# A change to a kernel

A Trainium2 kernel in Tile. Each change is traced through the code before it is run; then its result is given, and at the end why.

## The inputs

From the reference program:

~~~python
D_MODEL = 2048
BATCH = 1
SEQ = 256
DEPTH = 1
SSM_HEAD_DIM = 64
SSM_HEADS = D_MODEL // SSM_HEAD_DIM
D_SSM = SSM_HEADS * SSM_HEAD_DIM
SSM_GROUPS = 8
HEADS_PER_GROUP = SSM_HEADS // SSM_GROUPS
D_STATE = 128
CONV_WIDTH = 4
SSD_CHUNK = 128
D_XBC = D_SSM + 2 * SSM_GROUPS * D_STATE
ATT_HEAD_DIM = 128
ATT_HEADS = D_MODEL // ATT_HEAD_DIM
D_ATT = ATT_HEADS * ATT_HEAD_DIM
DILATION_PAIRS = ((128, 1), (512, 4), (2048, 16))
ATT_BLOCK = 128
D_MIX = D_SSM + D_ATT
IN_SPLITS = (D_SSM,
             D_SSM + D_XBC,
             D_SSM + D_XBC + SSM_HEADS,
             D_SSM + D_XBC + SSM_HEADS + D_ATT,
             D_SSM + D_XBC + SSM_HEADS + 2 * D_ATT)
D_IN_PROJ = D_SSM + D_XBC + SSM_HEADS + 3 * D_ATT
D_FF = 4 * D_MODEL
EPS = 1e-6
kernel_name = "hymba_ssd_dilated_swa_sqrelu"
_drawn_inputs = setup_inputs
def setup_inputs(seed: int = 0) -> dict:
    key = jax.random.key(seed)
    ks = jax.random.split(key, 16)
    L = DEPTH
    def gain(k, n):
        return 1.0 + 0.1 * jax.random.normal(k, (L, n), jnp.float32)
    dt0 = jnp.exp(jax.random.uniform(ks[5], (L, SSM_HEADS), jnp.float32,
                                     math.log(1e-3), math.log(1e-1)))
    dt_bias = dt0 + jnp.log(-jnp.expm1(-dt0))
    return {
        "x": jax.random.normal(ks[0], (BATCH, SEQ, D_MODEL), jnp.float32),
        "norm_mix_pre": gain(ks[1], D_MODEL),
        "w_in": jax.random.normal(ks[2], (L, D_MODEL, D_IN_PROJ), jnp.float32) * D_MODEL ** -0.5,
        "conv_w": jax.random.normal(ks[3], (L, CONV_WIDTH, D_XBC), jnp.float32) * CONV_WIDTH ** -0.5,
        "conv_b": 0.01 * jax.random.normal(ks[4], (L, D_XBC), jnp.float32),
        "dt_bias": dt_bias,
        "a_log": jnp.log(jax.random.uniform(ks[6], (L, SSM_HEADS), jnp.float32, 1.0, 16.0)),
        "d_skip": gain(ks[7], SSM_HEADS),
        "ssm_norm_w": gain(ks[8], D_SSM),
        "w_out": jax.random.normal(ks[9], (L, D_MIX, D_MODEL), jnp.float32) * D_MIX ** -0.5,
        "norm_mix_post": gain(ks[10], D_MODEL),
        "norm_mlp_pre": gain(ks[11], D_MODEL),
        "w_up": jax.random.normal(ks[12], (L, D_MODEL, D_FF), jnp.float32) * D_MODEL ** -0.5,
        "w_down": jax.random.normal(ks[13], (L, D_FF, D_MODEL), jnp.float32) * D_FF ** -0.5,
        "norm_mlp_post": gain(ks[14], D_MODEL),
    }
def setup_inputs(seed=0):
    import zlib
    import numpy as np
    out = dict(_drawn_inputs(seed))
    spreads = {}
    factors = {'conv_b': 5.587}
    for name, (base, spread) in spreads.items():
        noise = np.random.default_rng([zlib.crc32(name.encode()), seed]).standard_normal(out[name].shape)
        drawn = base * np.exp(spread * noise) if base else spread * noise
        out[name] = __import__('jax').numpy.asarray(drawn.astype(out[name].dtype))
    for name, factor in factors.items():
        out[name] = (out[name] * factor).astype(out[name].dtype)
    return out
~~~

## The kernel

This version passes the check below. Parts that the changes do not touch are left out, as marked.

~~~python
from collections import deque
from contextlib import ExitStack, contextmanager
import numpy as np
import concourse.bass as bass
import concourse.tile as tile
from concourse import mybir
from concourse._compat import with_exitstack
F32 = mybir.dt.float32
F32R = mybir.dt.float32r
BF16 = mybir.dt.bfloat16
U16 = mybir.dt.uint16
AF = mybir.ActivationFunctionType
ALU = mybir.AluOpType
P = 128
S = 256
D = 2048
NT = S // P
NK = D // P
DSSM = 2048
NG = 8
HPG = 4
HD = 64
NST = 128
NH = 16
DH = 128
DFF = 8192
EPS = 1e-6
COL_Z = 0
COL_X = DSSM
COL_B = COL_X + DSSM
COL_C = COL_B + NG * NST
COL_DT = COL_C + NG * NST
COL_Q = COL_DT + 32
COL_K = COL_Q + NH * DH
COL_V = COL_K + NH * DH
NB = 512
KB = 2
EARLY = 5
MASKED = -1.0e30
PAIRS = ((128, 1), (512, 4), (2048, 16))
AHEAD = 1_000_000
BUFS = 5
RAWS = 4
LAG_DOWN = 3
WARM = 6
STAY = 4
SUMS = 10
FINE = 6
FIRST = 3
UP_SEVENS = (1, 3, 4, 6)
V_SEVENS = (1, 3, 5, 6)
QK_SEVENS = (1, 3, 5, 6)
PAIRS_AHEAD = 4
# ... lines 54 to 60 left out
    def ln_count(q, k):
        d = q[:, None] - k[None, :]
        n = sum(((d >= 0) & (d <= w) & (d % r == 0)).astype(np.int64) for w, r in PAIRS)
        return np.where(n > 0, np.log(np.maximum(n, 1)), MASKED)
# ... lines 65 to 68 left out
def hymba_layer(ctx: ExitStack, tc: tile.TileContext, x, norm_mix_pre, w_in, conv_w, conv_b, dt_bias, a_log,
# ... lines 70 to 75 left out
    cp = ctx.enter_context(tc.tile_pool(name="cp", bufs=1))
    edge = ctx.enter_context(tc.tile_pool(name="edge", bufs=1, side="right"))
    edge.tile([P, 120], F32, name="edge_r")
    wp = ctx.enter_context(tc.tile_pool(name="wp", bufs=1))
    big = ctx.enter_context(tc.tile_pool(name="big", bufs=1))
    pacc = ctx.enter_context(tc.tile_pool(name="pacc", bufs=6, space=bass.MemoryType.PSUM))
    psm = ctx.enter_context(tc.tile_pool(name="psm", bufs=2, space=bass.MemoryType.PSUM))
    dram = ctx.enter_context(tc.tile_pool(name="dram", bufs=1, space=bass.MemoryType.DRAM))
    us = []
    def new_u():
        a, b, c = (big.tile([P, n, 2, S], F32R, name=name)
                   for n, name in ((SUMS, "ua"), (KB, "ub"), (NK - SUMS - KB, "uc")))
        us[:] = [(a, k) for k in range(SUMS)] + [(b, k) for k in range(KB)] + [(c, k) for k in range(NK - SUMS - KB)]
    def u(k):
        t, i = us[k]
        return t[:, i]
    new_u()
    sh = big.tile([P, NK, S], F32R, name="sh")
    sl = big.tile([P, NK, S], F32R, name="sl")
    att = {}
    def part(k):
        if k < NK:
            return sh, sl, k
        i, r = divmod(k - NK, NK // 2)
        return (*att[i], r)
    mid = ExitStack()
    fp = mid.enter_context(tc.tile_pool(name="fp", bufs=1))
    ident = cp.tile([P, P], F32, name="ident")
    cst = fp.tile([P, consts.shape[1] - P], F32, name="cst")
# ... lines 105 to 108 left out
    ones = cp.tile([P, P], F32, name="ones")
    half = cp.tile([P, 16], F32, name="half")
    cp.tile([P, 80], F32, name="edge_l")
    def bank():
        return pacc.tile([P, NB], F32, name="acc")
    def psmall():
        return psm.tile([P, NB], F32, name="ps")
    def rsqrt_mean(dst, sums, n):
        m = cp.tile(list(sums.shape), F32, name="rm", bufs=2)
        nc.vector.tensor_scalar(m, sums, 1.0 / n, EPS, op0=ALU.mult, op1=ALU.add)
        nc.gpsimd.tensor_tensor(dst, m, half[:, :sums.shape[1]], op=ALU.pow)
    def split(hi, lo, src, scale=None):
        if scale is None:
            return (nc.scalar.activation(hi, src, AF.Copy),
                    nc.vector.tensor_tensor(lo, src, hi.bitcast(F32), op=ALU.subtract))
        return (nc.scalar.activation(hi, src, AF.Copy, scale=scale),
                nc.vector.scalar_tensor_tensor(lo, src, scale, hi.bitcast(F32), op0=ALU.mult, op1=ALU.subtract))
    def fetch(src, k0, c0, step=KB, into=None, pair=None):
        raw = wp.tile([P, KB, NB], F32, name="raw", bufs=RAWS) if into is None else into
        if pair is not None:
            nc.sync.dma_start(raw[:, 0], pair)
            loaded[:] = [nc.sync.dma_start(raw[:, 1], src[(k0 + 1) * P:(k0 + 2) * P, c0:c0 + NB])]
            return raw
        for j in range(0, KB, step):
            rs = slice((k0 + j) * P, (k0 + j + step) * P)
            loaded[:] = [nc.sync.dma_start(raw[:, j:j + step], src[rs, c0:c0 + NB].rearrange("(k p) n -> p k n", p=P))]
        return raw
    loaded = []
    def tmp():
        if "own" in room:
            room["own"].rotate(1)
            return room["own"][0]
        return hp.tile([P, NB], F32, name="r", bufs=4)
    def sum_tile():
        return room["sum"] if "own" in room else hp.tile([P, KB, NB], F32, name="e")
    room = {}
    def in_place_of_u():
        a, b = big.tile([P, SUMS, 2, S], F32R, name="ua"), big.tile([P, KB, 2, S], F32R, name="ub")
        room["sums"] = [a[:, k] for k in range(SUMS)] + [b[:, k] for k in range(KB)]
        c = big.tile([P, NK - SUMS - KB, NB], F32, name="uc")
        room["raw"] = [c[:, k:k + KB] for k in range(0, NK - SUMS - KB, KB)]
        room["turn"] = -RAWS
        room["acts"] = part
        sums_of.clear()
    def tiles_of(t, columns):
        return [t[:, :, c0:c0 + NB] for c0 in columns]
    def beside_up(raws, turn, halves=None):
        room["sums"] = [v[:, k:k + KB] for k in range(0, NK // 2, KB) for v in att[1]]
        b = hp.tile([P, NT, NB], F32, name="hb")
        room["shared"] = [[b[:, t] for t in range(NT)],
                          [hp.tile([P, NB], F32, name="wpost", bufs=2) for _ in range(NT)]]
        a = hp.tile([P, 3 * KB, NB], F32, name="ha")
        in_a = [a[:, k:k + KB] for k in range(0, 3 * KB, KB)]
        halves = in_a.pop(0) if halves is None else halves
        room["halves"] = deque(halves[:, i].bitcast(U16) for i in range(KB))
        room["raw"], room["turn"], room["acts"], room["chain"] = [*raws, *in_a], turn, act_u, True
        room["of_halves"], room["of_a"] = halves, in_a
        sums_of.clear()
    def beside_down():
        a = hp.tile([P, 3 * KB, 2, S], F32R, name="ha")
        room["sums"] = [a[:, k] for k in range(3 * KB)]
        room["raw"], room["turn"], room["acts"], room["then"] = [mws[2]], 0, part, more_beside_down
        sums_of.clear()
    def more_beside_down():
        b = hp.tile([P, KB, 2, S], F32R, name="hb")
        room["sums"] += [b[:, k] for k in range(KB)]
        room["sums"] += [hp.tile([P, 2, S], F32R, name="wpost", bufs=2) for _ in range(2)]
        m = new_mw(1, F32R)
        room["sums"] += [m[:, t].rearrange("p (b s) -> p b s", b=2) for t in range(NT)]
    def fetch_next(src, k0, c0, pair=None):
        turn = room["turn"]
        room["turn"] += 1
        n = turn % (RAWS + len(room["raw"])) - RAWS
        into = None if turn < 0 or n < 0 else room["raw"][n]
        with ExitStack() as order:
            for last in loaded if room.get("chain") else ():
                order.enter_context(tc.issue_after(last.ins))
            return fetch(src, k0, c0, into=into, pair=pair)
    def parts():
        return [wp.tile([P, KB, NB], F32R, name=n, bufs=BUFS) for n in ("hi", "lo")]
    def fetch_last(src, k0, c0):
        return fetch_next(src, k0, c0)
    product = {}
    behind = []
    line, newest = {}, {}
    @contextmanager
    def in_line():
        with ExitStack() as order:
            for last in line.values():
                order.enter_context(tc.issue_after(last.ins))
            yield
    def split_in_line(hi, lo, raw):
        with in_line():
            line["act"], line["dve"] = split(hi, lo, raw)
            newest["act"] = line["act"]
    def add_in_line(dst, a, b, op=ALU.add):
        with in_line():
            line["dve"] = nc.vector.tensor_tensor(dst, a, b, op=op)
# ... lines 207 to 209 left out
    def order_of(ks, by_seven):
        return [(k, k in by_seven) for k in ks]
    def blocks_of(n):
        return n if isinstance(n, tuple) else (n * NB, (n + 1) * NB)
    def plan(name, src, n, order, by_seven):
        orders[name, n] = order_of(order, by_seven)
        pairs.extend((src, blocks_of(n), k) for k in order if k in by_seven)
    def next_pair():
        if not pairs:
            return
        src, (ca, c), k = pairs.pop(0)
        cb = slice(c, c + NB)
        d = places[len(paired) % len(places)]
        if len(paired) < len(places):
            nc.gpsimd.dma_start(d[:, 0:1], room["pairs"])
        nc.gpsimd.dma_start(d, src[k * KB * P:(k * KB + 1) * P, cb])
        nc.gpsimd.dma_start(d, src[(k * KB + 1) * P:(k * KB + 2) * P, cb], accum_op=ALU.add)
        paired.append((src, ca, k, d))
    paired = []
    places = [dram.tile([P, NB], F32, name=f"pair{i}") for i in range(PAIRS_AHEAD + 1)]
    def pair_of(src, ca, k):
        next_pair()
        s_, c_, k_, d = paired[turn_of["pair"]]
        assert (s_ is src) and (c_, k_) == (ca, k), (c_, k_, ca, k)
        turn_of["pair"] += 1
        return d
    turn_of = {"pair": 0}
    def weights(src, k0, c0, fetch=fetch):
        with tc.high_priority(offset=AHEAD):
            raw = fetch(src, k0, c0)
            hi, lo = parts()
            if fetch is fetch_next:
                split_in_line(hi, lo, raw)
                return hi, lo
            line.clear()
            with ExitStack() as order:
                while behind:
                    order.enter_context(tc.issue_after(behind.pop().ins))
                newest["act"] = split(hi, lo, raw)[0]
        return hi, lo
    waiting = deque()
    def pump(n=1):
        for _ in range(n):
            if waiting:
                work = waiting.popleft()
                if next(work, work) is not work:
                    waiting.append(work)
    def drain():
        while waiting:
            pump()
    beside, flying = deque(), deque()
    def pump_beside():
        if not beside:
            return
        work = beside.popleft()
        with tc.issue_after(newest["act"].ins):
            next(work)
        flying.append([work, 0])
    def land_beside(steps=2):
        for one in flying:
            one[1] += 1
        if flying and flying[0][1] > steps:
            with tc.issue_after(newest["act"].ins):
                next(flying.popleft()[0], None)
        if not (beside or flying) and "then" in room:
            room.pop("then")()
    def drain_beside():
        while beside or flying:
            pump_beside()
            land_beside(0)
    def row_tile(dst, t, parts, k0, acts, begin, end, cs=slice(0, NB)):
        hi, lo = parts
        ts = slice(t * P, (t + 1) * P)
        for j in range(KB):
            a_h, a_l, r = acts(k0 * KB + j)
            nc.tensor.matmul(dst[:, cs], a_h[:, r, ts], hi[:, j, cs], start=begin and j == 0, stop=False)
            nc.tensor.matmul(dst[:, cs], a_h[:, r, ts], lo[:, j, cs], start=False, stop=False)
            product[t] = nc.tensor.matmul(dst[:, cs], a_l[:, r, ts], hi[:, j, cs], start=False, stop=end and j == KB - 1)
    def row_tiles(src, c0, ks, acc, acts, first=True, last=True, lag=0, at_end=None, pumps=1, fetch=fetch, halves=None):
        held = {}
        n = len(ks)
        for i in range(n + lag):
            if i < n:
                held[i] = weights(src, ks[i] * KB, c0, fetch)
            for t, at in ((0, i), (1, i - lag)):
# ... lines 295 to 301 left out
                else:
                    row_tile(acc[t], t, held[at], ks[at], acts, first and at == 0, last and at == n - 1)
                if at == n - 1 and at_end:
                    at_end(t, acc[t])
            pump(pumps)
    def gemm_tokens(src, c0, acts, nk, lag=0, at_end=None, pumps=1):
        acc = [bank() for _ in range(NT)]
        row_tiles(src, c0, range(nk // KB), acc, acts, True, True, lag, at_end, pumps)
        return acc
    sums_of = {}
    def sums_of_acts(k):
        if k in sums_of:
            return sums_of[k]
        places = room["sums"][2 * len(sums_of):][:2]
        h_, l_, r = room["acts"](k * KB)
        with tc.high_priority(offset=AHEAD):
            a, c = (tmp().rearrange("p (i s) -> p i s", s=P) for _ in range(2))
            ah_, al_ = (v[:, r:r + KB].bitcast(F32).rearrange("p j (t s) -> p j t s", t=NT) for v in (h_, l_))
            nc.vector.tensor_tensor(a.rearrange("p (j t) s -> p j t s", t=NT), ah_, al_, op=ALU.add)
            nc.vector.tensor_tensor(c[:, 0:2], a[:, 0::3], a[:, 1:2].to_broadcast([P, 2, P]), op=ALU.subtract)
            nc.vector.tensor_tensor(c[:, 2], a[:, 0], c[:, 1], op=ALU.add)
            nc.vector.tensor_tensor(c[:, 3], a[:, 2], c[:, 2], op=ALU.subtract)
            ch, cl = (v.rearrange("p b (t s) -> p (b t) s", t=NT) for v in places)
            split(ch, cl, c)
        sums_of[k] = ch, cl
        return ch, cl
    def seven(src, ca, cb, k, acc, more, first, last):
        ch, cl = sums_of_acts(k)
        h_, l_, r = room["acts"](k * KB)
        with tc.high_priority(offset=AHEAD):
# ... lines 332 to 345 left out
        def block(j, t):
            return tuple(v[:, r + j, t * P:(t + 1) * P] for v in (h_, l_))
        def summed(i):
            return ch[:, i], cl[:, i]
        for dst, (a_h, a_l), (hi, lo), j, own in (
# ... lines 351 to 353 left out
                (acc[2], block(1, 1), hl_t, 0, False)):
            nc.tensor.matmul(dst, a_h, hi[:, j], start=own and first, stop=False)
            nc.tensor.matmul(dst, a_h, lo[:, j], start=False, stop=False)
            nc.tensor.matmul(dst, a_l, hi[:, j], start=False, stop=own and last)
    def combine_new(dst, more):
        with tc.high_priority(offset=AHEAD):
            a, b = dst
            u = tmp()
            nc.scalar.activation(a[0], more[0], AF.Copy)
            nc.vector.tensor_tensor(u, a[0], more[2], op=ALU.subtract)
            nc.vector.tensor_tensor(a[1], more[3], u, op=ALU.add)
            nc.vector.tensor_tensor(b[0], more[1], u, op=ALU.add)
            nc.vector.tensor_tensor(b[1], more[3], b[0], op=ALU.add)
# ... lines 367 to 383 left out
    def unit(src, n, order, last, acc, more, combine, lag=0, at_end=(None, None), first=True, ending=None,
             ready=None, halves=None):
        cols = blocks_of(n)
        sevens = [k for k, by_seven in order if by_seven]
        for i, (k, by_seven) in enumerate(order):
            if i >= 2:
                pump_beside()
            if i + 1 < len(order) and order[i + 1][1]:
                sums_of_acts(order[i + 1][0])
            if by_seven:
                if k == sevens[0]:
                    drain()
                    if ready:
                        ready()
                seven(src, *cols, k, acc, more, k == sevens[0], k == sevens[-1])
            else:
                for b in range(2):
                    row_tiles(src, cols[b], [k], acc[b::2], room["acts"], first and i == 0, False,
                              fetch=fetch_next)
            land_beside()
            if k == sevens[-1]:
                drain_beside()
                combine(more)
        for b in range(2):
            if b and ending:
                ended.append(ending(cols[b], last, acc))
            else:
                row_tiles(src, cols[b], last, acc[b::2], room["acts"], False, True, lag if b else 0, at_end[b],
                          fetch=fetch_last if b else fetch_next, halves=halves if b else None)
    def features():
        return [bank().rearrange("p (b s) -> p b s", b=2) for _ in range(4)]
    def products(acc, hi, lo, k0, order):
        for f, j in order:
            nc.tensor.matmul(acc[f], hi[:, j, f * P:(f + 1) * P], u(k0 + j), start=k0 + j == 0, stop=False,
                             skip_group_check=True)
        for f, j in order:
            nc.tensor.matmul(acc[f][:, 0], lo[:, j, f * P:(f + 1) * P], u(k0 + j)[:, 0], start=False,
                             stop=k0 + j == NK - 1, skip_group_check=True)
    def gemm_features(src, c0, begun=None, pumps=(1,)):
        acc = features()
        for k0 in range(0, NK, KB):
            hi, lo = weights(src, k0, c0) if k0 or begun is None else begun
            edges = k0 in (0, NK - KB)
            for fs in [(f,) for f in range(4)] if edges else [range(4)]:
                products(acc, hi, lo, k0, [(f, j) for f in fs for j in range(KB)])
            pump(pumps[k0 // KB % len(pumps)])
        return acc
    def added(dst, acc):
        with tc.high_priority(offset=AHEAD):
            for f, a in enumerate(acc):
                nc.scalar.activation(dst[:, f], a[:, 1], AF.Copy)
                nc.vector.tensor_tensor(dst[:, f], a[:, 0], dst[:, f], op=ALU.add)
    def act_u(k):
        t, i = us[k]
        return t[:, :, 0], t[:, :, 1], i
    sq1 = cp.tile([P, NT, 4], F32, name="sq1")
    rstd = cp.tile([P, NT], F32, name="rstd")
    par = cp.tile([P, P], F32, name="par")
    cw = fp.tile([P, 4, 32], F32, name="cw")
    bias_b = fp.tile([P, 32], F32, name="bias_b")
    a_b = fp.tile([P, 32], F32, name="a_b")
    skip_b = fp.tile([P, 32], F32, name="skip_b")
# ... lines 446 to 449 left out
    xp = xp_.enter_context(tc.tile_pool(name="xp", bufs=1, side="right", reuse_waits="tile"))
    xs0 = xp.tile([P, NT, D], F32, name="xs0")
    pre = xp.tile([16, P], F32, name="pre")
    rows = xp.tile([64, P], F32, name="rows")
    crow = xp.tile([P, P], F32, name="crow")
    def warm(n):
        p = psmall()
        for _ in range(n):
            nc.tensor.matmul(p[:, 0:P], ones, ones, start=True, stop=True)
    def load_x(k0):
        cs = slice(k0 * P, (k0 + KB) * P)
        nc.sync.dma_start(xs0[:, :, cs], xt[:, :, cs])
    def load_parameters():
        for r, src in enumerate((norm_mlp_pre, ssm_norm_w)):
            nc.sync.dma_start(rows[16 * r:16 * r + 16], src[0].rearrange("(k p) -> k p", p=P))
        nc.sync.dma_start(rows[32:64], conv_b[0].rearrange("(k p) -> k p", p=P))
        nc.sync.dma_start(crow, conv_w[0].rearrange("w (k p) -> (w k) p", p=P))
        nc.sync.dma_start(cst, consts[:, P:])
        for dst, src in ((bias_b, dt_bias), (a_b, a_log), (skip_b, d_skip)):
            nc.sync.dma_start(dst, src[0].partition_broadcast(P))
    def turn_parameters():
        q = psmall()
        nc.tensor.transpose(q[:, 0:64], rows, ident[0:64, 0:64])
        nc.tensor.transpose(q[:, P:2 * P], crow, ident)
        nc.vector.tensor_copy(par[:, 16:80], q[:, 0:64])
        nc.vector.tensor_copy(cw.rearrange("p a b -> p (a b)"), q[:, P:2 * P])
    spare = [bank() for _ in range(2)]
    def turn_x(k0):
        q = [psmall() for _ in range(KB)] if k0 % (2 * KB) else spare
        for f in range(KB):
            for t in range(NT):
                ks = slice((k0 + f) * P, (k0 + f + 1) * P)
                nc.tensor.transpose(q[f][:, t * P:(t + 1) * P], xs0[:, t, ks], ident)
        return q
    def split_x(k0, q, f):
        return split(u(k0 + f)[:, 0], u(k0 + f)[:, 1], q[f][:, :S], w_pre[:, k0 + f:k0 + f + 1])
    def squares(i):
        c, t = divmod(i, NT)
        junk = xp.tile([P, NB], BF16, name="junk", bufs=2)
        nc.scalar.activation(junk, xs0[:, t, c * NB:(c + 1) * NB], AF.Square, accum_out=sq1[:, t, c:c + 1])
# ... lines 490 to 492 left out
        def load(k0):
            raws[k0] = fetch(w_in, k0, COL_B, step=1 if k0 < FINE else KB)
        def part(k0, hi, lo, js):
            split(hi[:, js], lo[:, js], raws[k0][:, js])
# ... lines 497 to 504 left out
        hi, lo = parts()
# ... lines 506 to 532 left out
    with tc.high_priority(offset=2 * AHEAD), tc.manual_schedule():
# ... lines 534 to 538 left out
        first = first_block()
# ... lines 540 to 543 left out
    sq = cp.tile([P, NT], F32, name="sq")
    nc.vector.tensor_reduce(sq, sq1, axis=mybir.AxisListType.X, op=ALU.add)
    rsqrt_mean(rstd, sq, D)
    def over_partitions(dst, col):
        p = psmall()
        for t in range(NT):
            dg = cp.tile([P, P], F32, name="dg", bufs=2)
            nc.vector.tensor_scalar(dg, ident, col[:, t:t + 1], None, op0=ALU.mult)
            nc.tensor.matmul(p[:, t * P:(t + 1) * P], ones, dg, start=True, stop=True)
        nc.vector.tensor_copy(dst, p[:, :S])
    rbc = cp.tile([P, S], F32, name="rbc")
    rbq = fp.tile([P, S], F32, name="rbq")
    mp = mid.enter_context(tc.tile_pool(name="mp", bufs=1))
    ssd = ExitStack()
    sp1 = ssd.enter_context(tc.tile_pool(name="sp1", bufs=1, side="right", reuse_waits="tile"))
    dt = fp.tile([P, NT, 32], F32, name="dt")
    dA = fp.tile([P, NT, 32], F32, name="dA")
    acs = fp.tile([P, NT, 32], F32, name="acs")
    eacs = fp.tile([P, 32], F32, name="eacs")
    toend = fp.tile([P, 32], F32, name="toend")
    acs_d = dram.tile([32, S], F32, name="acs_d")
    def steps():
        raw = sp1.tile([P, NK, 32], F32, name="raw_dt")
        nc.scalar.dma_start(raw, w_in[:, COL_DT:COL_DT + 32].rearrange("(k p) n -> p k n", p=P))
        wdt = sp1.tile([P, NK, 64], F32R, name="wdt")
        split(wdt[:, :, 0:32], wdt[:, :, 32:64], raw)
        room["pairs"] = wdt[:, 0, 32:33].bitcast(F32)
        with tc.high_priority(offset=AHEAD):
# ... lines 572 to 579 left out
        both = sp1.tile([64, S], F32, name="both")
# ... lines 581 to 585 left out
        with tc.high_priority(offset=AHEAD):
            y = sp1.tile([P, NT, 32], F32, name="dt_y")
# ... lines 588 to 590 left out
            e = sp1.tile([P, NT, 32], F32, name="dt_e")
            nc.vector.scalar_tensor_tensor(e, y, -1.0, y, op0=ALU.mult, op1=ALU.min)
            nc.scalar.activation(e, e, AF.Exp)
            r = sp1.tile([P, NT, 32], F32, name="dt_r")
            nc.vector.tensor_scalar(r, e, 2.0, None, op0=ALU.add)
            nc.vector.reciprocal(r, r)
            s = sp1.tile([P, NT, 32], F32, name="dt_s")
            nc.vector.tensor_mul(s, e, r)
            q = sp1.tile([P, NT, 32], F32, name="dt_q")
            nc.vector.tensor_mul(q, s, s)
            h = sp1.tile([P, NT, 32], F32, name="dt_h")
# ... lines 602 to 606 left out
            ea = sp1.tile([P, 32], F32, name="dt_a")
            nc.scalar.activation(ea, a_b, AF.Exp)
        yield
        with tc.high_priority(offset=AHEAD):
            for t in range(NT):
                nc.vector.scalar_tensor_tensor(dA[:, t], dt[:, t], -1.0, ea, op0=ALU.mult, op1=ALU.mult)
        for _ in range(7):
# ... lines 614 to 625 left out
        rowed = sp1.tile([32, S], F32, name="rowed")
        nc.vector.tensor_copy(rowed, p[:32, :S])
        nc.scalar.dma_start(acs_d, rowed)
    def conv_block(c0, ft0, acc=None):
        first = acc
        acc = acc or gemm_features(w_in, c0)
        dst = mp.tile([P, 4, S], F32, name="cT", bufs=5)
        for b in range(2):
            added(dst[:, 2 * b:2 * b + 2], acc[2 * b:2 * b + 2])
        if first:
            waiting.append(first_conv(dst, ft0))
        else:
            conv(dst, ft0)
        return dst
    def first_conv(dst, ft0):
        for _ in range(FIRST):
            yield
        over_partitions(rbc, rstd)
        nc.vector.tensor_scalar(rbq, rbc, DH ** -0.5, None, op0=ALU.mult)
        conv(dst, ft0)
    def conv(dst, ft0):
        for b in range(2):
            pad = sp1.tile([P, 2, S + 3], F32, name="pad", bufs=2)
# ... lines 649 to 659 left out
    def place_of_sums():
        room["sum"] = mp.tile([P, 4, S], F32, name="cT", bufs=5).rearrange("p (k f) s -> p k (f s)", k=KB)
    def own_places(tiles):
        own, total = tiles
        room["own"] = deque(own[:, t] for t in range(NT))
        room["sum"] = total
    def eight_banks():
        acc = [f() for f in (bank, psmall, bank, psmall)]
        return acc, [bank() for _ in range(2 * NT)]
    def gates(n):
        room["own"] = deque(mp.tile([P, NT, NB], F32, name="tk", bufs=3)[:, t] for t in range(NT))
# ... lines 671 to 673 left out
        gated = [mp.tile([P, NT, NB], F32, name="tk", bufs=3) for _ in range(2)]
        def end(b):
            def at_end(t, a):
                with tc.high_priority(offset=AHEAD):
                    v = gated[b][:, t]
                    nc.vector.tensor_tensor(v, a, v, op=ALU.subtract if b else ALU.add)
                    nc.scalar.activation(v, v, AF.Silu, scale=rstd[:, t:t + 1])
            return at_end
# ... lines 682 to 685 left out
    def ssd_group(sp, g, bT, cT, xT, z):
        hs = slice(HPG * g, HPG * (g + 1))
        bc = sp.tile([P, HPG, S], F32, name="bc")
# ... lines 689 to 695 left out
        cbm = sp.tile([P, NT, P], F32, name="cbm")
        nc.vector.tensor_tensor(cbm, p[:, :S].rearrange("p (c i) -> p c i", c=NT),
                                triu[:, None, :].to_broadcast([P, NT, P]), op=ALU.mult)
        bn = sp.tile([P, P], F32, name="bn")
# ... lines 700 to 704 left out
        xs = sp.tile([P, NT, HPG, HD], F32, name="xs")
        nc.scalar.activation(xs.rearrange("p c r d -> p c (r d)"), p, AF.Copy)
        xdt = sp.tile([P, NT, HPG, HD], F32, name="xdt")
        for c in range(NT):
            nc.vector.tensor_tensor(xdt[:, c], xs[:, c], dt[:, c, hs, None].to_broadcast([P, HPG, HD]), op=ALU.mult)
        xdd = sp.tile([P, HPG, HD], F32, name="xdd")
# ... lines 711 to 726 left out
        st = sp.tile([P, HPG * HD], F32, name="st")
# ... lines 728 to 730 left out
        yo = sp.tile([P, HPG, HD], F32, name="yo")
# ... lines 732 to 739 left out
        yg = sp.tile([P, NT, HPG * HD], F32, name="yg")
# ... lines 741 to 743 left out
        gs = sp.tile([P, NT], F32, name="gs")
        for c in range(NT):
            junk = sp.tile([P, HPG * HD], BF16, name="gj")
            nc.scalar.activation(junk, yg[:, c], AF.Square, accum_out=gs[:, c:c + 1])
        gr = sp.tile([P, NT], F32, name="gr")
# ... lines 749 to 757 left out
        with tc.high_priority(offset=200):
# ... lines 759 to 761 left out
    sp = ssd.enter_context(tc.tile_pool(name="sp", bufs=2, side="right", reuse_waits="tile"))
    zs = []
    for hb in range(2):
        bT = conv_block(COL_B + hb * NB, 16 + 4 * hb, first if hb == 0 else None)
        if hb == 0:
            waiting.append(steps())
        cT = conv_block(COL_C + hb * NB, 24 + 4 * hb)
        for xb in (2 * hb, 2 * hb + 1):
# ... lines 770 to 772 left out
            for j in range(2):
                g = 2 * xb + j
                waiting.append(ssd_group(sp, g, bT[:, g % 4], cT[:, g % 4], xT[:, 2 * j:2 * j + 2],
                                         zs[xb][:, :, j * 256:(j + 1) * 256]))
    def attention(ap, h, qT, kT, v):
# ... lines 778 to 785 left out
        for j, s in enumerate(pair):
            sm = ap.tile([P, 3 * P], F32, name="sm", bufs=4)
            mx = ap.tile([P, 2], F32, name="mx", bufs=4)
            den = ap.tile([P, 2], F32, name="den", bufs=4)
# ... lines 790 to 806 left out
        for j, p in enumerate(turned):
            pair[j] = ap.tile([P, 3 * P], F32, name="pT", bufs=4)
# ... lines 809 to 815 left out
        d_h, d_l, i = part(NK + h)
        split(d_h[:, i:i + 2], d_l[:, i:i + 2], o)
    def queries(c0, scale, pumps=(1,)):
        acc = gemm_features(w_in, c0, pumps=pumps)
        dst = mp.tile([P, 4, S], F32, name="cT", bufs=5)
        for b in range(2):
            d = dst[:, 2 * b:2 * b + 2]
            added(d, acc[2 * b:2 * b + 2])
            nc.vector.tensor_tensor(d, d, scale[:, None, :].to_broadcast([P, 2, S]), op=ALU.mult)
        return dst
    def keys_too(hb, pumps=(1,)):
        return queries(COL_Q + hb * NB, rbq, pumps), queries(COL_K + hb * NB, rbc, pumps)
    def sums_ahead():
        for k in V_SEVENS:
            sums_of_acts(k)
            yield
    def turned_heads(t, dst, r, p, later):
        for _ in range(later):
            yield
        with tc.issue_after(product[0].ins), tc.issue_after(product[1].ins):
            for f in range(4):
                nc.tensor.transpose(p[:, f * P:(f + 1) * P], r[:, f * P:(f + 1) * P], ident)
        nc.scalar.activation(dst[:, :, t * P:(t + 1) * P], p.rearrange("p (f s) -> p f s", f=4), AF.Copy)
    def keys_by_tokens(hb, last, acc, more):
        if hb == 1:
            rstq.append(mp.tile([P, NT], F32, name="rstq"))
            nc.vector.tensor_scalar(rstq[0], rstd, DH ** -0.5, None, op0=ALU.mult)
        rows, both = [], []
        def ready():
            rows[:] = [not_yet[1][:, t:t + NT] for t in (0, NT)]
            both.append(mp.tile([P, 4, S], F32, name="cT", bufs=5))
            both.append(mp.tile([P, 4, S], F32, name="cT", bufs=5) if hb == 1 else
                        mp.tile([P, NT, NB], F32, name="tk", bufs=3).rearrange("p t (f s) -> p (t f) s", s=S))
        def end(b):
            def at_end(t, a):
                with tc.high_priority(offset=AHEAD):
                    v = rows[b][:, t]
                    nc.vector.tensor_tensor(v, a, v, op=ALU.subtract if b else ALU.add)
                    nc.scalar.activation(v, v, AF.Copy, scale=(rstd if b else rstq[0])[:, t:t + 1])
                waiting.append(turned_heads(t, both[b], v, a, 1 - b))
            return at_end
        unit(w_in, qk_blocks[hb], orders["qk", qk_blocks[hb]], last, acc, more,
# ... lines 858 to 861 left out
    def two_values(vb, acc, more):
        values = []
        def ready():
            values[:] = [mp.tile([P, NT, NB], F32, name="tk", bufs=3) for _ in range(2)]
            if not more:
                more.extend(f() for f in (psmall, bank, psmall, bank))
        def end(b):
            def at_end(t, a):
                with tc.high_priority(offset=AHEAD):
                    v = values[b][:, t]
                    nc.vector.tensor_tensor(v, a, v, op=ALU.subtract if b else ALU.add)
                    nc.scalar.activation(v, v, AF.Copy, scale=rstd[:, t:t + 1])
            return at_end
# ... lines 875 to 878 left out
    def heads(*blocks):
        def lane(j):
            for i, (hb, qT, kT, v) in enumerate(blocks):
                if i:
                    yield
                yield from attention(ap, 4 * hb + j, qT[:, j:j + 2], kT[:, j:j + 2],
                                     v[:, :, j * DH:(j + 2) * DH].rearrange("p t (j d) -> p t j d", j=2))
        for j in (0, 2):
            waiting.append(lane(j))
    qk = [keys_too(0, (2, 1))]
    drain()
    ssd.close()
    bigr = ctx.enter_context(tc.tile_pool(name="bigr", bufs=1, side="right", reuse_waits="tile"))
    att[1] = [bigr.tile([P, NK // 2, S], F32R, name=name) for name in ("ah1", "al1")]
    not_yet = [bigr.tile([P, 2 * KB, NB], F32, name=name) for name in ("ah0", "al0")]
    tp_ = ExitStack()
    tp = tp_.enter_context(tc.tile_pool(name="tp", bufs=1, side="right", reuse_waits="tile"))
    more_raw, *of_sums = [tp.tile([P, KB, NB], F32, name=f"tp{i}") for i in range(3)]
# ... lines 897 to 899 left out
    room["raw"], room["turn"], room["acts"] = [not_yet[0][:, k:k + KB] for k in (0, KB)] + [more_raw], 0, act_u
    waiting.append(sums_ahead())
    eight = eight_banks()
    qk.append(keys_by_tokens(1, (7,), *eight))
# ... lines 904 to 907 left out
    att[0] = [bigr.tile([P, NK // 2, S], F32R, name=name) for name in ("ah0", "al0")]
    ap_ = ExitStack()
    ap = ap_.enter_context(tc.tile_pool(name="ap", bufs=2, side="right", reuse_waits="tile"))
    heads((0, *qk[0], vs[0]), (1, *qk[1], vs[1]))
    q3 = queries(COL_Q + 3 * NB, rbq, (1, 1, 0, 2, 1, 2, 2, 2))
    own_places([mp.tile([P, 4, S], F32, name="cT", bufs=5).rearrange("p (k f) s -> p k (f s)", k=KB) for _ in range(2)])
# ... lines 914 to 918 left out
    ssq = cp.tile([P, NT, 4], F32, name="ssq")
    ssh = cp.tile([P, NT, 4], F32, name="ssh")
    rm = cp.tile([P, NT], F32, name="rmix")
    rmlp = cp.tile([P, NT], F32, name="rmlp")
    rff = cp.tile([P, NT], F32, name="rff")
    def inverse_root(dst, m):
        nc.scalar.activation(m, m, AF.Sqrt)
        nc.vector.reciprocal(dst, m)
    def sums_but_last(sums, t):
        some = cp.tile([P, 1], F32, name="some", bufs=4)
        nc.vector.tensor_reduce(some, sums[:, t, 0:3], axis=mybir.AxisListType.X, op=ALU.add)
        nc.vector.tensor_scalar(some, some, D * EPS, None, op0=ALU.add)
        return some
    def scale_of(dst, sums, some, t):
        m = cp.tile([P, 1], F32, name="mean", bufs=2)
        nc.vector.tensor_scalar(m, sums[:, t, 3:4], some, 1.0 / D, op0=ALU.add, op1=ALU.mult)
        nc.gpsimd.tensor_tensor(dst[:, t:t + 1], m, half[:, 0:1], op=ALU.pow)
    def columns(n):
        return slice(n * NB, (n + 1) * NB)
    def in_mw(n):
        return [[mw_at(t, columns(n + b)) for t in range(NT)] for b in range(2)]
    def combine_onto(n, more):
        with tc.high_priority(offset=AHEAD):
            a, b = columns(n), columns(n + 1)
            u, v = tmp(), tmp()
            nc.scalar.activation(v, more[0], AF.Copy)
            nc.vector.tensor_tensor(u, v, more[2], op=ALU.subtract)
            nc.vector.tensor_tensor(mw_at(0, a), v, mw_at(0, a), op=ALU.add)
            nc.vector.tensor_tensor(mw_at(1, a), u, mw_at(1, a), op=ALU.add)
            nc.vector.tensor_tensor(mw_at(1, a), more[3], mw_at(1, a), op=ALU.add)
            nc.vector.tensor_tensor(u, more[1], u, op=ALU.add)
            nc.vector.tensor_tensor(mw_at(0, b), mw_at(0, b), u, op=ALU.subtract)
            nc.vector.tensor_tensor(u, more[3], u, op=ALU.add)
            nc.vector.tensor_tensor(mw_at(1, b), mw_at(1, b), u, op=ALU.subtract)
    def mixed(n, t, acc):
        cs = columns(n)
        nc.vector.tensor_tensor(mw_at(t, cs), acc, mw_at(t, cs), op=ALU.subtract if n % 2 else ALU.add)
        junk = hp.tile([P, NB], F32, name="junk")
        nc.scalar.activation(junk, mw_at(t, cs), AF.Square, accum_out=ssq[:, t, n:n + 1])
        nc.vector.tensor_mul(mw_at(t, cs), mw_at(t, cs), wpost[n])
    def mix_to_up(c0, ks, acc):
        up = [bank() for _ in range(NT)]
        banks, turned = [], {}
        weighed = hp.tile([P, NT, NB], F32, name="e")
        room_w = big.tile([P, SUMS, 2, S], F32R, name="ua").rearrange("p k b s -> p k (b s)")
        def tile_of(src, k, c0, at=None):
            raw = fetch(src, k * KB, c0)
            hi, lo = parts() if at is None else (room_w[:, at + KB * i:at + KB * (i + 1)] for i in range(2))
            split(hi, lo, raw)
            return hi, lo
        def out(t, i):
            row_tile(acc[1 + 2 * t], t, o[i], ks[i], part, False, i == len(ks) - 1)
        def weigh(i):
            w[i] = tile_of(w_up, i % 8, i // 8 * NB)
        def rows(t, i):
            row_tile(up[t], t, w[i], i, act_u, i == 0, i == NK // KB - 1)
        def mix(t, n):
            m = mw_at(t, columns(n))
            nc.vector.tensor_tensor(m, acc[n - 2 + 2 * t], m, op=ALU.subtract if n % 2 else ALU.add)
        def mix_square(t, n):
            junk = hp.tile([P, NB], F32, name="junk")
            nc.scalar.activation(junk, mw_at(t, columns(n)), AF.Square, accum_out=ssq[:, t, n:n + 1])
        def weight(t, n):
            nc.vector.tensor_mul(mw_at(t, columns(n)) if n == 2 else weighed[:, t], mw_at(t, columns(n)), wpost[n])
        def add(t, n):
            cs = columns(n)
            nc.vector.scalar_tensor_tensor(of_h(t, cs), weighed[:, t] if n == 3 else mw_at(t, cs), rm[:, t:t + 1],
                                           of_h(t, cs), op0=ALU.mult, op1=ALU.add)
        def turn(t, n):
            if len(banks) < 3:
                banks.append([bank() if banks else psmall() for _ in range(2)])
            p = turned[t, n] = banks[len(turned) % 3]
            for f in range(4):
                k = 4 * n + f
                nc.tensor.transpose(p[f % 2][:, f // 2 * P:(f // 2 + 1) * P], of_h(t, slice(k * P, (k + 1) * P)), ident)
        def take(t, i):
            for k in (2 * i, 2 * i + 1):
                f = k % 4
                split(*(u(k)[:, b, t * P:(t + 1) * P] for b in range(2)),
                      turned[t, k // 4][f % 2][:, f // 2 * P:(f // 2 + 1) * P], w_mlp[:, k:k + 1])
        def square(t, n):
            junk = hp.tile([P, NB], F32, name="junk")
            nc.scalar.activation(junk, of_h(t, columns(n)), AF.Square, accum_out=ssh[:, t, n:n + 1])
        o, w = {}, {}
        with tc.high_priority(offset=AHEAD), tc.manual_schedule():
# ... lines 1004 to 1100 left out
        for t in range(NT):
            waiting.append(first_hidden(t, up[t]))
        pump(NT)
        return w[8]
# ... lines 1105 to 1112 left out
    nc.scalar.activation(cp.tile([P, 1], F32, name="mean", bufs=2), att[1][1][:, NK // 2 - 1, 0:1].bitcast(F32), AF.Sqrt, scale=0.0, bias=ones[:, 0:1])
    mid.close()
    hp = ctx.enter_context(tc.tile_pool(name="hp", bufs=1, reuse_waits="tile"))
    hs = []
    def new_h(n=2):
        hs[:] = [hp.tile([P, NT, n * NB], F32, name=name) for n, name in ((3, "ha"), (1, "hb"))[:n]]
    def of_h(t, cs):
        i, c0 = divmod(cs.start, 3 * NB)
        return hs[i][:, t, c0:c0 + cs.stop - cs.start]
    mws = {}
    def new_mw(i, dt=F32):
        mws[i] = hp.tile([P, NT, NB if i else 2 * NB], dt, name=f"mw{i}")
        return mws[i]
    def mw_at(t, cs):
        i = max(0, cs.start // NB - 1)
        c0 = cs.start - (i + 1) * NB if i else cs.start
        return mws[i][:, t, c0:c0 + cs.stop - cs.start]
    hp.tile([P, S], F32, name="edge_h")
# ... lines 1131 to 1134 left out
    def load_wpost(src, n):
        wpost[n] = hp.tile([P, NB], F32, name="wpost", bufs=2)
        nc.scalar.dma_start(wpost[n], src[0][columns(n)].partition_broadcast(P))
# ... lines 1138 to 1141 left out
    more = [psmall(), bank(), psmall(), bank()]
    def whole(n):
        def at_end(t, a):
            with tc.high_priority(offset=2 * AHEAD):
                mixed(n, t, a)
        return at_end
    unit(w_out, 0, orders["out", 0], (14, 15), acc, more,
         lambda x: combine_new(in_mw(0), x), 0, (whole(0), whole(1)), first=False)
    for n in (2, 3):
        load_wpost(norm_mix_post, n)
# ... lines 1152 to 1155 left out
    def hidden(k, r):
        nc.scalar.activation(r, r, AF.Square)
        d_h, d_l, i = part(k)
        split(d_h[:, i:i + 2], d_l[:, i:i + 2], r)
    def first_hidden(t, acc):
        ts = slice(t * P, (t + 1) * P)
        r = hp.tile([P, NB], F32, name="r", bufs=4)
        nc.vector.tensor_scalar(r, acc, 0.0, rmlp[:, t:t + 1], op0=ALU.max, op1=ALU.mult)
        nc.scalar.activation(r, r, AF.Square)
        yield
        p = psmall()
        for f in range(4):
            nc.tensor.transpose(p[:, f * P:(f + 1) * P], r[:, f * P:(f + 1) * P], ident)
        split(sh[:, 0:4, ts], sl[:, 0:4, ts], p.rearrange("p (f s) -> p f s", f=4))
    unit(w_out, 2, orders["out", 2], (11, 13, 14, 15), acc, more,
         lambda x: combine_new(in_mw(2), x), ending=mix_to_up)
    begun = ended.pop()
    over_partitions(rbc, rmlp)
    h_d = dram.tile([P, NT, D], F32, name="h_d")
    by_half = []
    def add_and_square(t, acc, m, at, cs):
        added = mw_at(t, slice(3 * NB + at.start, 3 * NB + at.stop))
        nc.vector.tensor_add(added, acc[:, at], added)
        c = mw_at(t, slice(3 * NB + cs.start, 3 * NB + cs.stop))
        nc.scalar.activation(hp.tile([P, NB], F32, name="junk")[:, cs], c, AF.Square, accum_out=m)
    def first_half(acc):
        with tc.high_priority(offset=2 * AHEAD):
            m, some, both = cp.tile([P, 1], F32, name="mean", bufs=2), ssh[:, 0, 0:1], ssh[:, 0, 1:2]
            nc.vector.tensor_scalar(some, first3[1], 1.0 / D, None, op0=ALU.mult)
            add_and_square(1, acc, m, slice(0, NB), slice(0, NB // 2))
            by_half.extend((m, some, both))
    def finish(t, acc):
        with tc.high_priority(offset=(1 + t) * AHEAD):
            cs = columns(3)
            m = cp.tile([P, 1], F32, name="mean", bufs=2)
            if t:
                add_and_square(t, acc, m, slice(NB // 2, NB), slice(NB // 2, NB))
                m_a, some_a, some = by_half
                last = tmp()
                nc.vector.tensor_mul(last[:, :NB // 2], mw_at(t, slice(3 * NB, 3 * NB + NB // 2)), wpost[3][:, :NB // 2])
                nc.vector.scalar_tensor_tensor(some, m_a, 1.0 / D, some_a, op0=ALU.mult, op1=ALU.add)
                nc.vector.tensor_mul(last[:, NB // 2:], mw_at(t, slice(3 * NB + NB // 2, 4 * NB)), wpost[3][:, NB // 2:])
            else:
                some = cp.tile([P, 1], F32, name="mean", bufs=2)
                nc.vector.tensor_scalar(some, first3[t], 1.0 / D, None, op0=ALU.mult)
                add_and_square(t, acc, m, slice(0, NB), slice(0, NB))
            nc.scalar.activation(m, m, AF.Sqrt, scale=1.0 / D, bias=some)
            if not t:
                last = tmp()
                nc.vector.tensor_mul(last, mw_at(t, cs), wpost[3])
            nc.vector.reciprocal(rff[:, t:t + 1], m)
            if t:
# ... lines 1208 to 1210 left out
                dg = cp.tile([P, P], F32, name="dg", bufs=2)
                nc.scalar.activation(dg, ident, AF.Copy, scale=rff[:, t:t + 1])
                nc.tensor.matmul(p, dg, mw_at(t, columns(0)), start=False, stop=True)
                o = tmp()
                nc.scalar.activation(o, p, AF.Copy)
                nc.scalar.dma_start(ot[:, t, columns(0)], o)
            pieces = (slice(512, 768), slice(768, 1024), slice(1024, 1536), slice(1536, 2048))
# ... lines 1218 to 1221 left out
    def onto(n):
        def at_end(t, acc):
            m = mw_at(t, columns(n))
            nc.vector.tensor_tensor(m, acc, m, op=ALU.subtract if n % 2 else ALU.add)
        return at_end
    def copies(dst, src, step, blocks=range(4)):
        for n in blocks:
            for t in range(NT):
                with tc.issue_after((line.get("act") or product[1]).ins):
                    nc.scalar.dma_start(dst(t, columns(n)), src(t, columns(n)))
                if (n * NT + t + 1) % step == 0:
                    yield
    def out_of_place():
        yield from copies(in_dram, of_h, 4)
        beside_up([*tiles_of(mws[0], (0, NB)), mws[2]], -2 * RAWS, mws[1])
        for k in UP_SEVENS:
            sums_of_acts(k)
            yield
    def in_dram(t, cs):
        return h_d[:, t, cs]
    def up_end(fb, b):
        def at_end(t, acc):
            with tc.high_priority(offset=AHEAD):
                r = room["shared"][b][t]
                nc.vector.tensor_tensor(r, acc, r, op=ALU.subtract if b else ALU.add)
            beside.append(turned(t, 4 * fb, r))
        return at_end
    def turned(t, k, r):
        room["halves"].rotate(1)
        halves = room["halves"][0]
        ts = slice(t * P, (t + 1) * P)
        words = r.bitcast(U16)
        nc.scalar.activation(r, r, AF.Relu, scale=rmlp[:, t:t + 1])
        nc.scalar.activation(r, r, AF.Square)
        nc.scalar.activation(halves.rearrange("p (h n) -> p h n", h=2), words.rearrange("p (n h) -> p h n", h=2), AF.Copy)
        nc.sync.dma_start_transpose(words.rearrange("p (n s) -> p n s", s=P), halves)
        yield
        whole = hp.tile([P, NB], F32, name="junk")
        nc.scalar.activation(whole.bitcast(U16).rearrange("p (n h) -> p h n", h=2), words.rearrange("p (h n) -> p h n", h=2), AF.Copy)
        d_h, d_l, i = part(k)
        split(d_h[:, i:i + 4, ts], d_l[:, i:i + 4, ts], whole.rearrange("p (f s) -> p f s", f=4))
    def onto_new_mw(more):
        room["raw"], room["turn"] = [], 0
        new_mw(1)
        new_mw(2)
        combine_new(in_mw(2), more)
    waiting.appendleft(out_of_place())
    acc = gemm_features(w_up, NB, begun)
    for b in range(2):
        r = hp.tile([P, 2, S], F32, name="r", bufs=4)
# ... lines 1272 to 1276 left out
    for hf in range(2):
        if hf:
            beside_up([], 0)
        for fb in range(0 if hf else 2, 8, 2):
            unit(w_ups[hf], fb, orders[("up", hf), fb], (7,), acc, more,
# ... lines 1282 to 1291 left out
    def complete(n):
        def at_end(t, acc):
            m = mw_at(t, columns(n))
            nc.vector.tensor_add(m, acc, m)
            junk = hp.tile([P, NB], F32, name="junk")
            nc.scalar.activation(junk, m, AF.Square, accum_out=ssq[:, t, n:n + 1])
            nc.vector.tensor_mul(m, m, wpost[n])
            if n == 2:
                first3[t] = sums_but_last(ssq, t)
        return at_end
    in_place_of_u()
    in_u = room["raw"]
    room["raw"] = [*in_u, *room["of_a"]]
    room["chain"] = True
    def more_in_place():
        b = hp.tile([P, KB, 2, S], F32R, name="hb")
        room["sums"] += [b[:, k] for k in range(KB)]
        room["turn"] %= RAWS + len(room["raw"])
        room["raw"].append(room["of_halves"])
        for n in range(2):
            load_wpost(norm_mlp_post, n)
    room["then"] = more_in_place
    unit(w_downs[1], 0, orders[("down", 1), 0], (14, 15), acc, more,
         lambda x: combine_onto(0, x), 0, (complete(0), complete(1)))
    room["chain"] = False
    def onto_and_h(more):
        combine_onto(2, more)
        new_h()
        for n in (2, 3):
            load_wpost(norm_mlp_post, n)
        n = room["turn"] % (RAWS + len(room["raw"]))
        room["raw"], room["turn"] = in_u, min(n, RAWS + len(in_u)) % (RAWS + len(in_u))
        waiting.append(copies(of_h, in_dram, 2))
    unit(w_downs[1], 2, orders[("down", 1), 2], (7, 10, 14, 15), more, acc,
         onto_and_h, LAG_DOWN, (complete(2), finish), halves=first_half)
_INS = ['x', 'norm_mix_pre', 'w_in', 'conv_w', 'conv_b', 'dt_bias', 'a_log', 'd_skip', 'ssm_norm_w', 'w_out',
        'norm_mix_post', 'norm_mlp_pre', 'w_up', 'w_down', 'norm_mlp_post']
def kernel(**inputs):
# ... lines 1330 to 1335 left out
    for name, a in given.items():
        arrays[f"in_{name}_dram"] = a
        args.append(nc.dram_tensor(f"in_{name}_dram", a.shape, mybir.dt.from_np(a.dtype), kind="ExternalInput").ap())
    args.append(nc.dram_tensor("out_0_dram", (1, S, D), F32, kind="ExternalOutput").ap())
# ... lines 1340 to 1344 left out
~~~

## The check

Each version is built for the chip and then run in the instruction-level simulator with its race detector on. The run must end, and the outputs must be finite and agree with the reference within bounds. A version can fail by a data race, a semaphore race, a deadlock, NaN or inf, wrong values, a read of memory that it has not written, or a refusal by the build. The simulator fills memory that was never written with NaN and refuses most reads of bytes that still belong to an earlier tile. Tile gives a tile its slot at its first write; tiles of one tag take their slots in the order in which the code first writes them, while other ready work may be reordered; a deadlock over slots is found when the kernel is built.

## Change 1, to the kernel above

~~~diff
--- before.py
+++ after.py
@@ -159,15 +159,16 @@
                           [hp.tile([P, NB], F32, name="wpost", bufs=2) for _ in range(NT)]]
         a = hp.tile([P, 3 * KB, NB], F32, name="ha")
         in_a = [a[:, k:k + KB] for k in range(0, 3 * KB, KB)]
-        halves = in_a.pop(0) if halves is None else halves
-        room["halves"] = deque(halves[:, i].bitcast(U16) for i in range(KB))
+        halves = [in_a.pop(0), in_a.pop(0) if halves is None else halves]
+        room["halves"] = deque(v[:, i].bitcast(U16) for v in halves for i in range(KB))
         room["raw"], room["turn"], room["acts"], room["chain"] = [*raws, *in_a], turn, act_u, True
-        room["of_halves"], room["of_a"] = halves, in_a
+        room["of_halves"], room["of_a"], room["first"] = halves, in_a, 1
         sums_of.clear()
     def beside_down():
         a = hp.tile([P, 3 * KB, 2, S], F32R, name="ha")
         room["sums"] = [a[:, k] for k in range(3 * KB)]
         room["raw"], room["turn"], room["acts"], room["then"] = [mws[2]], 0, part, more_beside_down
+        room["first"] = 2
         sums_of.clear()
     def more_beside_down():
         b = hp.tile([P, KB, 2, S], F32R, name="hb")
@@ -386,7 +387,7 @@
         cols = blocks_of(n)
         sevens = [k for k, by_seven in order if by_seven]
         for i, (k, by_seven) in enumerate(order):
-            if i >= 2:
+            if i >= room.get("first", 0):
                 pump_beside()
             if i + 1 < len(order) and order[i + 1][1]:
                 sums_of_acts(order[i + 1][0])
@@ -1256,10 +1257,9 @@
         nc.scalar.activation(halves.rearrange("p (h n) -> p h n", h=2), words.rearrange("p (n h) -> p h n", h=2), AF.Copy)
         nc.sync.dma_start_transpose(words.rearrange("p (n s) -> p n s", s=P), halves)
         yield
-        whole = hp.tile([P, NB], F32, name="junk")
-        nc.scalar.activation(whole.bitcast(U16).rearrange("p (n h) -> p h n", h=2), words.rearrange("p (h n) -> p h n", h=2), AF.Copy)
+        nc.scalar.activation(halves.rearrange("p (n h) -> p h n", h=2), words.rearrange("p (h n) -> p h n", h=2), AF.Copy)
         d_h, d_l, i = part(k)
-        split(d_h[:, i:i + 4, ts], d_l[:, i:i + 4, ts], whole.rearrange("p (f s) -> p f s", f=4))
+        split(d_h[:, i:i + 4, ts], d_l[:, i:i + 4, ts], halves.bitcast(F32).rearrange("p (f s) -> p f s", f=4))
     def onto_new_mw(more):
         room["raw"], room["turn"] = [], 0
         new_mw(1)
@@ -1307,10 +1307,10 @@
         b = hp.tile([P, KB, 2, S], F32R, name="hb")
         room["sums"] += [b[:, k] for k in range(KB)]
         room["turn"] %= RAWS + len(room["raw"])
-        room["raw"].append(room["of_halves"])
+        room["raw"] += room["of_halves"]
         for n in range(2):
             load_wpost(norm_mlp_post, n)
-    room["then"] = more_in_place
+    room["then"], room["first"] = more_in_place, 2
     unit(w_downs[1], 0, orders[("down", 1), 0], (14, 15), acc, more,
          lambda x: combine_onto(0, x), 0, (complete(0), complete(1)))
     room["chain"] = False
~~~

### Trace

1. The hunks, in order.
   - `beside_up`: `halves` becomes a list of two [P, KB, NB] places. One is always `in_a.pop(0)` of tag "ha"; the other is the argument, or a second pop. `room["halves"]` grows from 2 to 4 U16 views, `in_a` shrinks by one, and `room["first"]` = 1.
   - `beside_down`: `room["first"]` = 2.
   - `unit`: the fixed `i >= 2` becomes `i >= room.get("first", 0)`.
   - `turned`: the "junk" tile `whole` goes. The recombined words go back into `halves`, and `split` reads `halves.bitcast(F32)`.
   - `more_in_place`: `room["raw"] += room["of_halves"]`, with `first` = 2 before the down unit.

2. Shapes. `mws[1]` is [P, NT, NB] F32 = [128, 2, 512], so `v[:, i]` is [128, 512] F32 and its bitcast is [128, 1024] U16. A slice of "ha" is [128, 2, 512], the same. `"p (n h) -> p h n"` gives [128, 2, 512] on both sides of the activation. `halves.bitcast(F32)` is [128, 512], and `"p (f s)"` with f=4 gives s=128, which matches `d_h[:, i:i + 4, ts]`. Everything is in SBUF and starts on 4 bytes. The operands are legal.

3. Can the recombination overwrite data that the transpose still reads? `dma_start_transpose(words..., halves)` reads `halves` and writes `words`; the new activation reads `words` and writes `halves`. Its read follows the transpose's write, and Tile waits for the full DMA completion on that edge, which covers the transpose's read of `halves` as well. No race there.

4. Could a later job reuse a view before an earlier one has landed? Each job uses `halves` as scratch only within its two phases. Phase one ends with data in `words`, and phase two starts from `words`. A rotation collision would add waits and not change values. The values of `r` live in `room["shared"]`, four places, one per (b, t), and `drain_beside()` at the last seven empties the jobs before the unit's `at_end` calls write them again.

5. The ring of `raw` places. In the first half, `beside_up([*tiles_of(mws[0], (0, NB)), mws[2]], -2 * RAWS, mws[1])` had 3 + 3 = 6 places and now has 3 + 2 = 5. In the second half `in_a` goes from 3 to 1 after two pops. `fetch_next` takes its modulus from `len(room["raw"])`, so the indices stay inside. In `more_in_place`, `of_halves` is now a list of two [P, KB, NB] places, and `+=` appends two entries of the right shape. This closes.

6. `first` = 1: at i=1 `pump_beside` uses `newest["act"]`, which `split_in_line` or `split` set at i=0 or earlier. Before `beside_up` the default is 0, but `beside` is filled only by `up_end`, so the function returns early. This is harmless.

7. Now the lifetime of "ha" in the first half. Who holds the new scratch, and until when? Four jobs per unit come from `beside.append(turned(t, 4 * fb, r))`, for b, t in {0, 1}. They are appended by `at_end` in the last row tiles, after the unit's `drain_beside()`. So the last up unit of hf=0 leaves four unstarted jobs. Each takes `room["halves"][0]` only when it starts. The deque is [ha0, ha1, mw1_0, mw1_1]. With `rotate(1)` before use the order is mw1_1, mw1_0, ha1, ha0, and three units (fb 2, 4, 6) of four jobs leave it aligned. The third and fourth jobs therefore use the old "ha".

8. What follows those units? The call lies in lines 1282 to 1291, which are left out, but `beside_down` is printed, and this diff gives it `first` = 2, so jobs are expected to be started in the unit after it. It does `a = hp.tile([P, 3 * KB, 2, S], F32R, name="ha")`: the same tag, in a pool of bufs=1. Its six views become `room["sums"]`, the places of the first three sums. By contrast, new "hb", "wpost" and `new_mw(1, F32R)` are made in `more_beside_down`, which `land_beside` calls only when `not (beside or flying)`. Before the change the scratch in this half was `mws[1]` alone, covered by that rule. "ha" is not covered.

9. Running the down unit by hand with `first` = 2:
   - i=2 starts job 1; i=3 starts job 2.
   - i=4 starts job 3 (old ha1), and job 1 lands (its count reaches 3).
   - i=5 starts job 4 (old ha0), and job 2 lands.
   - i=6 lands job 3; i=7 lands job 4, with its write and read of old ha0. Only then does `then` run.

   The new "ha" is first written by `split(ch, cl, c)` in `sums_of_acts`, one trip before the first seven. If that seven is at trip s ≤ 7, the new tile's first write is coded before the old tile's last accesses. The old slot is released only after all its accessors, so that split must wait for job 4.

10. Can job 4 run without that split? Its phases are under `tc.issue_after(newest["act"].ins)`, the weight split of trip 5 for the start and trip 7 for the landing. Those splits need `parts()`, "hi" and "lo" with bufs=5. The seven at s reads `ch, cl`, so its matmuls on the sums cannot run. It also writes the `acc` banks, `acc[1]` among them from `summed(3)`, so later `row_tile` accumulations into that bank stay behind it. Their weight parts are not freed. Each plain trip takes two pairs of parts. The seven needs at least its two column blocks (part of its body is left out). With s around 1 to 4, the trips up to 7 need well over five pairs. The weight splits are also chained by `split_in_line`. The cycle is: sum split → release of old "ha" → job 4 → weight split of trip 7 → free "hi" → seven's matmuls → sum split.

11. Does a seven come that early? The list `orders[("down", 0), ...]` is set in left-out lines. What is printed points one way. `beside_down` provides three sums at once and the rest only after the jobs land, which has a use only if sevens, or their sums, precede trip 8. The k of the last units' columns are the late ones, so early k are ready for sums. A first seven at trip 8 or later would avoid the cycle.

12. The second half, for comparison: `in_place_of_u` takes "ua", "ub" and "uc", and no new "ha" is made before `new_h()` in `onto_and_h`, which comes after the unit's `drain_beside`. The "ha" scratch is safe there.

13. Weighing. Shapes, races and the ring close. The one open fault is the old "ha" kept as scratch past `beside_down`, which renews that tag at once with one slot. It would show as a slot cycle when the kernel is built, not as wrong data, because Tile holds the new tile back until the release. The unseen order of the down unit is the remaining doubt. The forecast is a deadlock.

Verdict before the run: it deadlocks (chance of passing: 25 in 100).

### Result

The version deadlocked.

~~~text
DeadlockException: Deadlock detected!
Tile ha_9103 (needed by I-9186, InstActivation from kernel.py::122) is waiting for a slot of tag 'ha' (without tag= or offset=, a tile's tag is its name) of pool 'hp' (bufs=1); all of that tag's slots are held by ha_7892.
Tile hi_9354 (needed by I-9356, InstActivation from kernel.py::122) is waiting for a slot of tag 'hi' (without tag= or offset=, a tile's tag is its name) of pool 'wp' (bufs=5); all of that tag's slots are held by hi_9243, hi_9247, hi_9307, hi_9346, hi_9350.
Tile r_9383 (needed by I-9385, InstTensorTensor from kernel.py::322) is waiting for a slot of tag 'r' (without tag= or offset=, a tile's tag is its name) of pool 'hp' (bufs=4); all of that tag's slots are held by r_9181, r_9281, r_9338, r_9382.
Tile raw_9510 (needed by I-9511, InstDMACopy from kernel.py::134) is waiting for a slot of tag 'raw' (without tag= or offset=, a tile's tag is its name) of pool 'wp' (bufs=4); all of that tag's slots are held by raw_9390, raw_9408, raw_9432, raw_9492.
If the tiles on a line above must be live at the same time, raise bufs= for their tag or give some of them another tag.
  line 1340, in kernel: with tile.TileContext(nc) as tc:
~~~

## Trying a fix

Steps 7 to 10 found it: `ha_9103`, needed by the split I-9186, waits on `ha_7892`, still scratch of unstarted jobs; `hi_9354` waits with five "hi" held. `beside_down` must confine late jobs to `mws[1]`, whose renewal already waits for them, keeping the early sums.

~~~diff
--- before.py
+++ after.py
@@ -170,4 +170,5 @@
         room["raw"], room["turn"], room["acts"], room["then"] = [mws[2]], 0, part, more_beside_down
         room["first"] = 2
+        room["halves"] = deque(room["of_halves"][1][:, i].bitcast(U16) for i in range(KB))
         sums_of.clear()
     def more_beside_down():
~~~

Jobs choose scratch when they start, so the four left over no longer touch old "ha", and its release needs only the finished up work. Two views now serve four jobs: job 3 fills a view before job 1 lands in it, but job 1 reads only its own `words`, so that adds a wait and changes no value. The remaining doubts are the left-out call order and a later slot shortage in the second half. Chance of passing: 80 in 100.

The patched version passed the check.

The run confirms that the kernel builds and passes once the late jobs use only `mws[1]`; the patched version was not run on a chip. The patch cures the fault. It gives up the four scratch views in that down unit. One forecast phrase is false: job 1 does not read "only its own `words`", since its `split` reads `halves.bitcast(F32)`, though only after job 1 has rewritten that view.

## Why change 1 failed

One tag with one slot cannot start its next tile before the old tile's last access, as the check's slot rule and the deadlock text show. Before change 1, the scratch in this half was `mws[1]` alone, and `more_beside_down` renews that tag only when `beside` and `flying` are empty. No unstarted job then needed "ha" when `beside_down` renewed it.

On a chip. The build stops while the instructions are being ordered, so no program exists and nothing reaches a chip.

The trace in hindsight. Steps 7 to 10 decided it. Steps 7 to 9 hold, and so does the cycle in step 10, but one detail of step 10 is false: `pump_beside()` runs at the top of trip 5, before that trip's weights are split, so job 4 starts behind a weight split of trip 4, not of trip 5. The cycle does not need that detail, since job 4 lands behind a weight split of trip 7. Recounted: the deque has 4 views, three units of four jobs leave it aligned, the third and fourth leftover jobs take "ha", the landings fall at trips 4, 5, 6 and 7, and the ring has 5 places. Steps 8, 10 and 11 leaned on left-out lines: the call of `beside_down`, part of `seven`, and the order of the down unit. The deadlock bears out the early sum that step 11 inferred. The pass of the patched version bears out that old "ha" scratch was a link of the cycle. The waits for "r" and "raw", which the trace did not name, went with it.

To carry over. When a change moves scratch for deferred jobs into a tile, find the next tile of that tag that will need its slot, and where that tile is first written. Check that each deferred job can finish with the old tile without needing work that waits on the new one.
